# A change to a kernel

A Trainium2 kernel in raw Bass. Each change is traced through the code before it is run; then its result is given, and at the end why.

## The inputs

From the reference program:

~~~python
D_MODEL = 1024
BATCH = 1
SEQ = 256
DEPTH = 4
N_MIXERS = 3
N_SB = (DEPTH + 2) // 3
N_ML = (DEPTH + 1) // 3
N_MLA = DEPTH // 3
BLOCK_Q = 128
EPS = 1e-6
SB_HEADS = 16
SB_HEAD_DIM = D_MODEL // SB_HEADS
ML_HEADS = 8
ML_V_DIM = D_MODEL // ML_HEADS
ML_QK_DIM = ML_V_DIM // 2
ML_CHUNK = 64
ML_CONV = 4
ML_QK_COLS = 2 * ML_HEADS * ML_QK_DIM
ML_IN_COLS = ML_QK_COLS + 2 * D_MODEL + 2 * ML_HEADS
MLA_HEADS = 16
MLA_NOPE = 64
MLA_ROPE = 32
MLA_V = 64
MLA_Q_RANK = 384
MLA_KV_RANK = 256
MLA_IN_COLS = MLA_Q_RANK + MLA_KV_RANK + MLA_ROPE
ROPE_THETA = 10000.0
D_FF = 2816
kernel_name = 'interleaved_sb_mlstm_mla_macaron'
_drawn_inputs = setup_inputs
def setup_inputs(seed: int = 0) -> dict:
    key = jax.random.key(seed)
    ks = iter(jax.random.split(key, 32))
    D = D_MODEL
    def w(shape, fan_in):
        return jax.random.normal(next(ks), shape, jnp.float32) * (fan_in ** -0.5)
    def gain(shape):
        return 1.0 + 0.01 * jax.random.normal(next(ks), shape, jnp.float32)
    x = jax.random.normal(next(ks), (BATCH, SEQ, D), jnp.float32)
    positions = jnp.broadcast_to(jnp.arange(SEQ, dtype=jnp.int32)[None, :], (BATCH, SEQ))
    return {
        'x': x,
        'positions': positions,
        'ln_ffn1': gain((DEPTH, D)),
        'ffn1_wi': w((DEPTH, D, 2 * D_FF), D),
        'ffn1_wo': w((DEPTH, D_FF, D), D_FF),
        'ln_mix': gain((DEPTH, D)),
        'ln_ffn2': gain((DEPTH, D)),
        'ffn2_wi': w((DEPTH, D, 2 * D_FF), D),
        'ffn2_wo': w((DEPTH, D_FF, D), D_FF),
        'sb_w_in': w((N_SB, D, 3 * D), D),
        'sb_w_out': w((N_SB, D, D), D),
        'ml_w_in': w((N_ML, D, ML_IN_COLS), D),
        'ml_conv_w': w((N_ML, ML_CONV, ML_QK_COLS), ML_CONV),
        'ml_b_igate': 0.1 * jax.random.normal(next(ks), (N_ML, ML_HEADS), jnp.float32),
        'ml_b_fgate': jnp.linspace(3.0, 6.0, ML_HEADS, dtype=jnp.float32)[None, :]
                      + 0.1 * jax.random.normal(next(ks), (N_ML, ML_HEADS), jnp.float32),
        'ml_head_gain': gain((N_ML, ML_HEADS, ML_V_DIM)),
        'ml_w_out': w((N_ML, D, D), D),
        'mla_w_in': w((N_MLA, D, MLA_IN_COLS), D),
        'mla_g_q': gain((N_MLA, MLA_Q_RANK)),
        'mla_w_uq': w((N_MLA, MLA_Q_RANK, MLA_HEADS * (MLA_NOPE + MLA_ROPE)), MLA_Q_RANK),
        'mla_g_kv': gain((N_MLA, MLA_KV_RANK)),
        'mla_w_ukv': w((N_MLA, MLA_KV_RANK, MLA_HEADS * (MLA_NOPE + MLA_V)), MLA_KV_RANK),
        'mla_w_out': w((N_MLA, MLA_HEADS * MLA_V, D), MLA_HEADS * MLA_V),
        'ln_final': gain((D,)),
    }
def setup_inputs(seed=0):
    import zlib
    import numpy as np
    out = dict(_drawn_inputs(seed))
    spreads = {}
    factors = {'ln_ffn1': 6.359,
     'ln_mix': 4.24,
     'ln_ffn2': 7.535,
     'ml_b_igate': 64.0,
     'ml_head_gain': 64.0,
     'mla_g_q': 31.171,
     'mla_g_kv': 29.129,
     'ln_final': 31.772}
    for name, (base, spread) in spreads.items():
        noise = np.random.default_rng([zlib.crc32(name.encode()), seed]).standard_normal(out[name].shape)
        drawn = base * np.exp(spread * noise) if base else spread * noise
        out[name] = __import__('jax').numpy.asarray(drawn.astype(out[name].dtype))
    for name, factor in factors.items():
        out[name] = (out[name] * factor).astype(out[name].dtype)
    return out
~~~

## The kernel

This version passes the check below. Parts that the changes do not touch are left out, as marked.

~~~python
from contextlib import ExitStack
import concourse.bass as bass
from concourse import mybir
F32 = mybir.dt.float32
F32R = mybir.dt.float32r
BF16 = mybir.dt.bfloat16
I32 = mybir.dt.int32
ACT = mybir.ActivationFunctionType
ALU = mybir.AluOpType
AX = mybir.AxisListType.X
P = 128
SEQ = 256
TT = SEQ // P
D = 1024
KD = D // P
NCOL = 512
HALVES = D // NCOL
EPS = 1e-6
DEPTH = 4
D_FF = 2816
FC = 256
CHUNKS = D_FF // FC
RING = 3
PCOLS = 2048
# ... lines 25 to 27 left out
SB_SCALE = 64 ** -0.5
ML_HEADS = 8
ML_SCALE = 64 ** -0.5
MLA_HEADS = 16
NOPE, ROPE, VD = 64, 32, 64
# ... lines 33 to 38 left out
TWO_PI = 6.283185307179586
TWO_PI_PARTS = (6.28125, 0.0019350051879882812, 3.019916050561733e-07)
# ... lines 41 to 48 stand in the diff
GAIN_Q, GAIN_KV, GAIN_HEAD, CONV_W = 0, 3, 5, 13
N_GAINS_1 = 3 * DEPTH * KD
N_GAINS_2 = CONV_W + 4 * KD
# ... lines 52 to 57 left out
        self.tiles, self.cols, self.gain, self.sources = tiles, cols, gain, sources
# ... lines 59 to 75 left out
def trunk(nc, x, positions, ln_ffn1, ffn1_wi, ffn1_wo, ln_mix, ln_ffn2, ffn2_wi, ffn2_wo,
# ... lines 77 to 79 left out
    with ctx:
        def sb(name, shape, dt=F32):
            return ctx.enter_context(nc.sbuf_tensor(name, shape, dt))
        def sem(name):
            return ctx.enter_context(nc.semaphore(name))
        raw = sb("raw", [P, RING, PCOLS])
        whi = sb("whi", [P, RING, PCOLS], F32R)
        wlo = sb("wlo", [P, RING, PCOLS], F32R)
        h = sb("h", [P, TT, D])
        xT_hi = sb("xT_hi", [P, KD, SEQ], F32R)
        xT_lo = sb("xT_lo", [P, KD, SEQ], F32R)
# ... lines 91 to 94 left out
        y = sb("y", [P, TT, D])
        gains1 = sb("gains1", [P, N_GAINS_1])
# ... lines 97 to 105 stand in the diff
        rstd = sb("rstd", [P, TT])
        minus_half = sb("minus_half", [P, 16])
# ... lines 108 to 110 left out
        psum = ctx.enter_context(nc.psum_tensor("psum", [P, 8, NCOL], F32))
        def carve(start, *dims):
            n = 1
            for d in dims:
                n *= d
            assert start + n <= MIX_COLS, (start, n)
            v = mix[:, start:start + n]
            if len(dims) == 2:
                v = v.rearrange("p (a b) -> p a b", a=dims[0])
            if len(dims) == 3:
                v = v.rearrange("p (a b c) -> p a b c", a=dims[0], b=dims[1])
            return v, start + n
        stage, at0 = carve(0, TT, NCOL)
# ... lines 124 to 131 stand in the diff
        mo, at = carve(at, TT, D)
        g_rows, at = carve(at, 9, SEQ)
        g_i, g_f, g_t, g_F, g_a, g_em, g_one, g_min = (g_rows[0:ML_HEADS, j, :] for j in range(8))
        g_M = g_rows[:, 8, :]
        gate_raw, at = carve(at, SEQ)
        gate_in, at = carve(at, TT, 2 * ML_HEADS)
        gate_T, at = carve(at, 4, ML_HEADS)
        den, at = carve(at, TT, GROUP)
        mssq, at = carve(at, 2, TT * GROUP)
        mrms, at = carve(at, 2, TT * GROUP)
        sel, at = carve(at, ML_HEADS, P)
        ml_wt = mix[:, at:at + 3 * NCOL]
        q_in, at = carve(at, 4, 3 + SEQ)
        q_out, at = carve(at, 4, SEQ)
        ml_sw = mix[:, at:at + 3 * NCOL]
        k_in, at = carve(at, 4, 3 + SEQ)
        k_out, at = carve(at, 4, SEQ)
        conv_in, conv_out = (q_in, k_in), (q_out, k_out)
        lqT, at = carve(0, MLA_HEADS, SEQ)
        lkT, at = carve(at, MLA_HEADS, SEQ)
        lv, at = carve(at, TT, D)
        lq, at = carve(at, TT * GROUP, QK)
        lk, at = carve(at, TT * GROUP, QK)
        angle, at = carve(at, 4, HALF)
        turns, at = carve(at, 4, HALF)
        trig, at = carve(at, 4, HALF)
        inv_freq, at = carve(at, HALF)
        kr, at = carve(at, TT, ROPE)
        rope_tmp, at = carve(at, 4, TT * GROUP, HALF)
        pos_f, at = carve(at, TT)
        lssq, at = carve(at, 2, TT)
        lms, at = carve(at, 2, TT)
        lrms, at = carve(at, 2, TT)
        lmax, at = carve(at, 8)
        lneg, at = carve(at, 8)
        lsum, at = carve(at, 2, 8)
        linv, at = carve(at, 8)
        lc, _ = carve(at, TT, MLA_IN)
        l_px, at = carve(at, 3 * NCOL)
        l_pT, at = carve(at, 3 * NCOL)
# ... lines 172 to 174 left out
        lo_ready = sem("lo_ready")
        piece_used = sem("piece_used")
        proj_done = sem("proj_done")
        proj_read = sem("proj_read")
        silu_done = sem("silu_done")
        tr_done = sem("tr_done")
        tr_hi = sem("tr_hi")
        tr_read = sem("tr_read")
        acc_done = sem("acc_done")
        h_done = sem("h_done")
        ssq_done = sem("ssq_done")
        rstd_done = sem("rstd_done")
# ... lines 187 to 191 left out
        gains_ready = sem("gains_ready")
        y_ready = sem("y_ready")
# ... lines 194 to 199 stand in the diff
        abs_done = sem("abs_done")
# ... lines 201 to 209 stand in the diff
        gate_ln = sem("gate_ln")
        gate_m = sem("gate_m")
# ... lines 212 to 237 left out
        pool_chain = sem("pool_chain")
        final_done = sem("final_done")
# ... lines 240 to 246 stand in the diff
                s.index, s.piece0, s.block0, s.fill0, s.plain0, s.y0 = len(subs), pieces, blocks, fills, plains, ys
                if part != 1:
# ... lines 249 to 253 left out
                else:
                    s.kind, j = ("sb", "ml", "mla")[i % 3], i // 3
                    gain = GAIN_MIX + i * KD
# ... lines 257 to 263 stand in the diff
                        ps = [rows_piece(ml_w_in[j], 4 * a, 4, b * NCOL, NCOL, gain + 4 * a)
                              for b in range(6) for a in range(2)]
# ... lines 266 to 276 left out
                    s.out0 = pieces + len(ps)
                    ps += [rows_piece(w_out, 2 * a, 2, 0, D, None if head_gain is None else OWN + head_gain + 2 * a)
# ... lines 279 to 285 stand in the diff
                plains += s.n_plain
                s.norm_fill0 = fills - 4
# ... lines 288 to 293 left out
        def ffn_piece(s, role, c):
            if role == "C":
                return down_piece(s.wo, c)
            part = "AB".index(role)
# ... lines 298 to 309 left out
        def load(sp, p, m, c=0):
            slot = m % RING
            if not isinstance(c, int) or m + 3 * c >= RING:
                sp.wait_ge(lo_ready, m + 3 * c - (RING - 1))
            for a, b, ca, cb, src in p.sources:
                dst = raw[:, slot, 0:p.tiles * p.cols].rearrange("p (k n) -> p k n", k=p.tiles)[:, a:b, ca:cb]
# ... lines 316 to 329 left out
        def convert_dve(dve, p, m, c=0):
# ... lines 331 to 337 left out
            for k in range(p.tiles):
                r = slice(k * p.cols, (k + 1) * p.cols)
                last = dve.scalar_tensor_tensor(wlo[:, slot, r], raw[:, slot, r], gain_col(p.gain + k), hi[:, r],
# ... lines 341 to 350 left out
        def project(pe, slot, t, bank, k0, tiles, cols, first, last):
            for k in range(tiles):
                m = passes(pe, psum[:, bank, 0:cols], xT_hi[:, k0 + k, t * P:(t + 1) * P],
                           xT_lo[:, k0 + k, t * P:(t + 1) * P], slot, slice(k * cols, (k + 1) * cols),
                           first and k == 0, last and k == tiles - 1)
            return m
        def out_group(pe, slot, g, xh, xl, k0, first, last):
            t, nh = GROUPS[g]
# ... lines 359 to 362 left out
        def split_act(act, q, src, dst_hi):
            act.wait_ge(tr_done, q + 1)
            act.activation(dst_hi, src, ACT.Copy).then_inc(tr_hi, 1)
        def split_dve(dve, q, src, dst_hi, dst_lo):
            dve.wait_ge(tr_hi, q + 1)
            dve.tensor_tensor(dst_lo, src, dst_hi.bitcast(F32), ALU.subtract).then_inc(tr_read, 1)
        def fill_pe(pe, src, bank, t, nh):
            for j in range(4):
                m = pe.transpose(psum[:, bank, j * P:(j + 1) * P],
                                 src[:, t, nh * NCOL + j * P:nh * NCOL + (j + 1) * P], ident[:, :])
            m.then_inc(tr_done, 1)
        def fill_split(eng, q, bank, t, k0):
            src = psum[:, bank, :].rearrange("p (j n) -> p j n", j=4)
            hi, lo = (v[:, k0:k0 + 4, t * P:(t + 1) * P] for v in (xT_hi, xT_lo))
            if eng is nc.scalar:
                split_act(eng, q, src, hi)
            else:
                split_dve(eng, q, src, hi, lo)
# ... lines 381 to 397 stand in the diff
                if j == 0 and g in (1, 2):
                    converts(act, convert_act, g - 1)
# ... lines 400 to 406 stand in the diff
                t, nh = GROUPS[g]
                if g < 3:
                    dve.wait_ge(acc_done, 3 * (j - 1) + g + 1)
                else:
                    dve.wait_ge(piece_used, subs[j - 1].piece0 + subs[j - 1].n_pieces)
                hs = h[:, t, nh * NCOL:(nh + 1) * NCOL]
                dve.scalar_tensor_tensor(hs, psum[:, g, :], scale, hs, op0=ALU.mult, op1=ALU.add).then_inc(h_done, 1)
# ... lines 414 to 416 left out
                residual(2)
            if j == len(subs):
# ... lines 419 to 428 stand in the diff
            norm_split(dve, j, 3)
        def first_piece(pe, j):
# ... lines 431 to 447 stand in the diff
            pe.wait_ge(lo_ready, n + 1)
            for g in range(4):
                m = out_group(pe, n % RING, g, xh, xl, k0, False, True)
# ... lines 451 to 456 stand in the diff
            n0, b0, f0 = s.piece0, s.block0, s.fill0
            def up(m, c, part, banks):
                pe.wait_ge(lo_ready, m + 3 * c + 1)
                for t in range(TT):
                    i = project(pe, m % RING, t, banks[t], 4 * part, 4, 2 * FC, part == 0, part == 1)
                    if part and t == 0:
                        i.then_inc(proj_done, 1)
                i.then_inc(piece_used, 1)
            def hid_fill(c, q):
                pe.wait_ge(proj_read, 2 * (b0 + 1) + 2 * c)
# ... lines 467 to 472 left out
            def chunk(c, last=False):
# ... lines 474 to 485 left out
                i.then_inc(piece_used, 1)
            pe.wait_ge(tr_read, norm_fill0(s.index) + 4)
            up(n0 + 1, 0, 1, UP[0])
            chunk(1)
            with pe.Fori(2, CHUNKS - 1) as c:
# ... lines 491 to 499 stand in the diff
                for t in range(TT):
                    if t == 0:
                        act.wait_ge(proj_done, b0 + 1 + c)
                    else:
                        act.wait_ge(piece_used, n0 + 2 if isinstance(c, int) and c == 0 else n0 + 1 + 3 * c)
                    act.activation(silu[:, t, :], psum[:, banks[t], 0:FC], ACT.Silu,
                                   scale=rstd[:, t:t + 1]).then_inc(silu_done, 1)
# ... lines 507 to 519 left out
            act.wait_ge(rstd_done, 2 * (s.index + 1))
            gate(0, UP[0])
            chunk(1)
# ... lines 523 to 529 stand in the diff
            def product(c, banks):
                for t in range(TT):
                    dve.wait_ge(silu_done, 2 * CHUNKS * s.ffn + t + 1 + 2 * c)
                    dve.scalar_tensor_tensor(hid[:, t, :], psum[:, banks[t], FC:2 * FC], rstd[:, t:t + 1],
                                             silu[:, t, :], op0=ALU.mult, op1=ALU.mult).then_inc(proj_read, 1)
            def split(c):
                split_dve(dve, s.fill0 + c, psum[:, 6, :], hidT_views(hidT_hi), hidT_views(hidT_lo))
            def chunk(c, last=False):
                convert_dve(dve, ffn_piece(s, "C", c - 1), n0 + 1, c)
                split(c - 1)
                if last:
                    converts(dve, convert_dve, n0 + 3 * CHUNKS - 1)
                else:
# ... lines 543 to 549 stand in the diff
            converts(dve, convert_dve, n0 + 2, n0 + 3)
            dve.wait_ge(rstd_done, 2 * (s.index + 1))
            product(0, UP[0])
            chunk(1)
# ... lines 554 to 559 stand in the diff
            if t == 0:
                eng.wait_ge(proj_done, s.block0 + b + 1)
            else:
                eng.wait_ge(piece_used, s.piece0 + last + 1)
        def block_piece(pe, s, b, n, k0, first, last, between=None):
            m = s.piece0 + n
            p = piece_at(m)
            pe.wait_ge(lo_ready, m + 1)
# ... lines 568 to 576 left out
        def plain_fill(pe, s, f, bank, blocks_in, width):
            if f >= 2:
                pe.wait_ge(plain_read, s.plain0 + f - 1)
            for j, b in enumerate(blocks_in):
                i = pe.transpose(psum[0:width, bank, j * P:(j + 1) * P], b, ident[:, :])
            i.then_inc(plain_T, 1)
        def y_fill(pe, s, g, bank):
            pe.wait_ge(y_ready, s.y0 + g + 1)
            if g:
                pe.wait_ge(tr_read, s.norm_fill0 - 4 + g)
            for k in range(2):
                for t in range(TT):
                    i = pe.transpose(psum[:, bank, (k * TT + t) * P:(k * TT + t + 1) * P],
                                     y[:, t, (2 * g + k) * P:(2 * g + k + 1) * P], ident[:, :])
            i.then_inc(tr_done, 1)
        def y_split(eng, s, g, bank):
            hi, lo = (v[:, 2 * g:2 * g + 2, :].rearrange("p k n -> p (k n)") for v in (xT_hi, xT_lo))
            if eng is nc.scalar:
                split_act(eng, s.norm_fill0 - 4 + g, psum[:, bank, :], hi)
            else:
                split_dve(eng, s.norm_fill0 - 4 + g, psum[:, bank, :], hi, lo)
        def out_piece(pe, s, a, between={}):
# ... lines 599 to 608 left out
        def evacuate(dve, s, b, last, dst, scale=None):
            for t in range(TT):
                block_wait(dve, s, b, t, last)
                src = psum[:, pair(b)[t], 0:dst.shape[2]]
                if scale is None:
                    i = dve.tensor_scalar(dst[:, t, :], src, rstd[:, t:t + 1], None, ALU.mult)
                else:
                    i = dve.tensor_scalar(dst[:, t, :], src, rstd[:, t:t + 1], scale, ALU.mult, ALU.mult)
                i.then_inc(proj_read, 1)
        def scores_pe(pe, g, bank, k_T, q, start):
            fresh = set()
            shared_banks[0] += 1
            for hh, kt in ((2, 0), (1, 0), (0, 0), (1, 1), (0, 1), (3, 1), (2, 1), (3, 0)):
                rows, k = slice(64 * (hh % 2), 64 * (hh % 2) + 64), 2 * g + hh // 2
# ... lines 623 to 632 left out
        def mask_pe(pe, m, bank):
            for b in range(3):
                pe.matmul(psum[:, bank + b, :], ident_b[:, :], mask[:, 2 * m + (b // 2 if m == 2 else 1 - b // 2), :],
                          start=True, stop=False, skip_group_check=True)
        def banks3(bank):
# ... lines 638 to 829 stand in the diff
                block_piece(pe, s, b, n, 4 * ((n + 1) % 2), n % 2 == 1, n % 2 == 0, between)
            def gates():
                m = s.piece0 + 1
                pe.wait_ge(lo_ready, m + 1)
                for k in range(KD):
                    cols = slice(k * 2 * ML_HEADS, (k + 1) * 2 * ML_HEADS)
# ... lines 836 to 859 left out
            def transposes(part):
                pe.wait_ge(proj_read, 2 * (s.block0 + part + 1))
                for t in range(TT):
                    plain_fill(pe, s, 2 * part + t, 6 + t, [stage[:, t, j * P:(j + 1) * P] for j in range(4)], P)
# ... lines 864 to 874 left out
            def scores(g):
                pe.wait_ge(mqk_ready, 2)
                pe.wait_ge(wt_done, g + 1)
                scores_pe(pe, g, 0, mkT, mqT, True).then_inc(s_done, 1)
# ... lines 879 to 926 left out
            def conv(n):
                converts(act, convert_act, s.piece0 + n)
            def copies(part):
                for t in range(TT):
                    act.wait_ge(plain_T, s.plain0 + 2 * part + t + 1)
                    act.activation(conv_in[part][:, :, 3 + t * P:3 + (t + 1) * P],
                                   psum[:, 6 + t, :].rearrange("p (j n) -> p j n", j=4), ACT.Copy).then_inc(plain_read, 1)
# ... lines 934 to 998 left out
            def conv(n):
                converts(dve, convert_dve, s.piece0 + n)
            def evac(b, dst):
                evacuate(dve, s, b, 2 * b + 2, dst)
# ... lines 1003 to 1116 left out
        LT_SC, LT_AV = (0, 0, 4, 4), (3, 3, 7, 7)
# ... lines 1118 to 1231 left out
            def conv(n):
                converts(act, convert_act, s.piece0 + n)
# ... lines 1234 to 1238 left out
            def copies(f, dst, g):
                for t in range(TT):
                    act.wait_ge(plain_T, s.plain0 + f + t + 1)
                    act.activation(dst[0:QK, GROUP * g:GROUP * (g + 1), t * P:(t + 1) * P],
                                   psum[0:QK, 6 + t, :].rearrange("p (j n) -> p j n", j=4), ACT.Copy).then_inc(plain_read, 1)
# ... lines 1244 to 1309 left out
            def conv(n):
                converts(dve, convert_dve, s.piece0 + n)
# ... lines 1312 to 1471 left out
        def _(pool):
            chain = [0]
            def link(ins):
                chain[0] += 1
                ins.then_inc(pool_chain, 1)
                pool.wait_ge(pool_chain, chain[0])
            link(pool.memset(ident[:, :], 0.0))
            pool.affine_select(out=ident[:, :], in_=ident[:, :], compare_op=ALU.not_equal, fill=1.0, base=0,
                               pattern=[[-1, P]], channel_multiplier=1).then_inc(const_done, 1)
# ... lines 1481 to 1490 stand in the diff
                blocks4 = mask[:, 2 * m + 1, :].rearrange("p (a n) -> p a n", a=4)
                blocks2 = mask[:, 2 * m, :].rearrange("p (a b n) -> p a b n", a=2, b=2)
# ... lines 1493 to 1497 left out
            for j in range(len(subs) + 1):
                if j < len(subs) and "set_up" in MIXERS.get(subs[j].kind, {}):
                    MIXERS[subs[j].kind]["set_up"](pool, link)
                for t in range(TT):
                    pool.wait_ge(ssq_done, TT * j + t + 1)
# ... lines 1503 to 1508 stand in the diff
        def _(act):
# ... lines 1510 to 1514 left out
            for at, n, v in ((GAIN_Q, 3, mla_g_q), (GAIN_KV, 2, mla_g_kv)):
                act.dma_start(stage[at:at + n, 1, 0:P], v[0, :].rearrange("(k p) -> k p", p=P)).then_inc(par_loaded, 16)
            act.dma_start(stage[GAIN_HEAD:GAIN_HEAD + KD, 1, 0:P], ml_head_gain[0, :, :]).then_inc(par_loaded, 16)
# ... lines 1518 to 1525 left out
            act.wait_ge(gains_ready, 1)
            norm_act(act, 0)
            for s in subs:
                if s.kind == "ffn":
                    ffn_act(act, s)
                else:
                    MIXERS[s.kind]["act"](act, s, act_link)
# ... lines 1533 to 1539 stand in the diff
            chain = [0]
            def link(ins):
                chain[0] += 1
# ... lines 1543 to 1553 stand in the diff
                else:
# ... lines 1555 to 1557 left out
            for t in range(TT):
                dve.wait_ge(rstd_done, TT * len(subs) + t + 1)
                dve.scalar_tensor_tensor(y[:, t, :], h[:, t, :], rstd[:, t:t + 1], gain_row, op0=ALU.mult,
                                         op1=ALU.mult).then_inc(final_done, 1)
        @block.tensor
# ... lines 1563 to 1575 stand in the diff
                if s.kind == "ffn":
# ... lines 1577 to 1596 left out
~~~

## The check

Each version is built for the chip and then run in the instruction-level simulator with its race detector on. The run must end, and the outputs must be finite and agree with the reference within bounds. A version can fail by a data race, a semaphore race, a deadlock, NaN or inf, wrong values, a read of memory that it has not written, or a refusal by the build. The simulator fills memory that was never written with NaN and refuses most reads of bytes that still belong to an earlier tile. The race detector takes semaphore waits and drains, with what follows from them, as order. Queue order serves between TensorE's matmuls and transposes, except in the row-tile case below; on another engine it does not order a compute instruction's write after an earlier compute instruction's read, whatever the distance. It also counts as data races, when nothing orders them, two engines on one PSUM bank and 32-partition quadrant, reads included; two matmuls from different row tiles of one tiling mode into one bank and quadrant; and two Pool instructions in which different Q7 cores both read or both write the same 16 partitions, the cores being counted from each operand's start partition. A wait on an engine's compute instruction covers its earlier compute instructions. Most reads of SBUF or PSUM bytes last written under another tensor's name are refused, padding included.

## Change 1, to the kernel above

~~~diff
--- before.py
+++ after.py
@@ -41,8 +41,10 @@
 ROUND = 1.5 * 2.0 ** 23
 SIN_MAX = 3.1415925
 GROUP = 4
+ROW_KINDS = ('sb', '')
 KT0, KT1 = (0, NCOL, 2 * NCOL, 2 * NCOL + 256), (256, NCOL + 256, 384, NCOL + 384)
-GROUPS = [(t, nh) for t in range(TT) for nh in range(HALVES)]
+GROUPS = [(t, nh) for nh in range(HALVES) for t in range(TT)]
+FILL_BANK = (0, 1, 2, 7)
 UP = ((0, 1), (4, 5))
 OWN = 1000
 GAIN_FFN1, GAIN_MIX, GAIN_FFN2 = 0, DEPTH * KD, 2 * DEPTH * KD
@@ -97,9 +99,14 @@
         gains2 = sb("gains2", [P, N_GAINS_2])
         ident = sb("ident", [P, P])
         ident_b = sb("ident_b", [P, P], BF16)
-        neg_tri = sb("neg_tri", [P, P])
-        neg_ones = sb("neg_ones", [P, P])
-        ones = sb("ones", [P, 2])
+        tri_work = sb("tri_work", [P, 2, P])
+        neg_tri = sb("neg_tri", [P, P], F32R)
+        neg_ones = sb("neg_ones", [P, P], F32R)
+        sp_hi = sb("sp_hi", [P, 3 * NCOL], F32R)
+        sp_lo = sb("sp_lo", [P, 3 * NCOL], F32R)
+        ones = sb("ones", [P, P])
+        diag = sb("diag", [P, TT, P])
+        rows = sb("rows", [P, SEQ])
         mask = sb("mask", [P, 6, NCOL], BF16)
         ssq = sb("ssq", [P, TT])
         mean_sq = sb("mean_sq", [P, TT])
@@ -124,8 +131,7 @@
         qT, at = carve(at0, KD, SEQ)
         kT, at = carve(at, KD, SEQ)
         v_sb, at = carve(at, TT, D)
-        sb_e, at = carve(at, 2, 3 * NCOL)
-        sb_sp, at = carve(at, 2, 3 * NCOL)
+        sb_e, at = carve(at, 4, 3 * NCOL)
         mqT, at = carve(at0, 4, SEQ)
         mkT, at = carve(at, 4, SEQ)
         mv, at = carve(at, TT, D)
@@ -194,6 +200,9 @@
         plain_T = sem("plain_T")
         plain_read = sem("plain_read")
         pad_ready = sem("pad_ready")
+        diag_done = sem("diag_done")
+        rows_done = sem("rows_done")
+        rows_ready = sem("rows_ready")
         z_done = sem("z_done")
         even_done = sem("even_done")
         shared_banks = [0]
@@ -201,9 +210,10 @@
         exp_done = sem("exp_done")
         ln_done = sem("ln_done")
         sp_done = sem("sp_done")
+        sp_hi_done = sem("sp_hi_done")
+        sp_lo_done = sem("sp_lo_done")
         r_done = sem("r_done")
         w_done = sem("w_done")
-        av_done = sem("av_done")
         gate_moved = sem("gate_moved")
         gate_T_done = sem("gate_T_done")
         gate_abs = sem("gate_abs")
@@ -240,7 +250,7 @@
         gainrow_loaded = sem("gainrow_loaded")
         out_stored = sem("out_stored")
         subs, static = [], {}
-        pieces, blocks, fills, plains, ffns, sbs, ys = 0, 0, TT * HALVES, 0, 0, 0, 0
+        pieces, blocks, fills, plains, ffns, sbs, ys, row_sets = 0, 0, TT * HALVES, 0, 0, 0, 0, 0
         for i in range(DEPTH):
             for part in range(3):
                 s = Sub()
@@ -257,7 +267,7 @@
                     if s.kind == "sb":
                         cols = [D, 0, D + NCOL, NCOL, 2 * D, 2 * D + NCOL]
                         ps = [rows_piece(sb_w_in[j], 4 * a, 4, c, NCOL, gain + 4 * a) for c in cols for a in range(2)]
-                        s.n_blocks, s.n_plain, s.n_fills = 6, 8, 8
+                        s.n_blocks, s.n_plain, s.n_fills = 6, 0, 8
                         w_out, head_gain, s.inst = sb_w_out[j], None, sbs
                         sbs += 1
                     elif s.kind == "ml":
@@ -279,7 +289,9 @@
                            for a in range(4)]
                     s.n_pieces = len(ps)
                     static.update({pieces + n: p for n, p in enumerate(ps)})
-                    ys += 4
+                    ys += 0 if s.kind == "sb" else 4
+                s.rows0 = row_sets
+                row_sets += s.kind in ROW_KINDS
                 pieces += s.n_pieces
                 blocks += s.n_blocks
                 fills += s.n_fills
@@ -381,17 +393,14 @@
         def norm_fill0(j):
             return 0 if j == 0 else subs[j - 1].norm_fill0
         def norm_fill(pe, j, g):
-            q = norm_fill0(j) + g
             if j:
                 pe.wait_ge(h_done, 4 * (j - 1) + g + 1)
             else:
                 pe.wait_ge(x_loaded, 16 * TT)
-            if q >= 2:
-                pe.wait_ge(tr_read, q - 1)
-            fill_pe(pe, h, 7 - g % 2, *GROUPS[g])
+            fill_pe(pe, h, FILL_BANK[g], *GROUPS[g])
         def norm_split(eng, j, g):
             t, nh = GROUPS[g]
-            fill_split(eng, norm_fill0(j) + g, 7 - g % 2, t, 4 * nh)
+            fill_split(eng, norm_fill0(j) + g, FILL_BANK[g], t, 4 * nh)
         def norm_act(act, j):
             for g in range(4):
                 norm_split(act, j, g)
@@ -400,7 +409,7 @@
                 if g >= 2:
                     t = g - 2
                     if j:
-                        act.wait_ge(h_done, 4 * (j - 1) + 2 * t + 2)
+                        act.wait_ge(h_done, 4 * (j - 1) + 3 + t)
                     act.activation(y[:, t, :], h[:, t, :], ACT.Square, accum_out=ssq[:, t:t + 1]).then_inc(ssq_done, 1)
         def norm_dve(dve, j, scale):
             def residual(g):
@@ -419,10 +428,10 @@
                 residual(3)
                 return
             norm_split(dve, j, 0)
+            norm_split(dve, j, 1)
             if j:
                 residual(3)
-            norm_split(dve, j, 1)
-            if j == 0:
+            else:
                 converts(dve, convert_dve, 0)
             norm_split(dve, j, 2)
             converts(dve, convert_dve, subs[j].piece0 + 1)
@@ -431,17 +440,19 @@
             s, q = subs[j], norm_fill0(j)
             p = piece_at(s.piece0)
             slot = s.piece0 % RING
-            whole = p.tiles == KD
-            norm_fill(pe, j, 1)
             norm_fill(pe, j, 2)
             pe.wait_ge(lo_ready, s.piece0 + 1)
-            for t in range(TT):
-                if t:
-                    norm_fill(pe, j, 3)
-                pe.wait_ge(tr_read, q + 2 * t + (2 if whole else 1))
-                m = project(pe, slot, t, UP[0][t], 0, p.tiles, p.cols, True, whole)
-                if whole and t == 0:
-                    m.then_inc(proj_done, 1)
+            if s.kind == "sb":
+                pe.wait_ge(tr_read, q + 2)
+                m = turned_half(pe, s, 0, 0, 0)
+                norm_fill(pe, j, 3)
+                m = turned_half(pe, s, 0, 0, 1)
+            else:
+                for t in range(TT):
+                    if t:
+                        norm_fill(pe, j, 3)
+                    pe.wait_ge(tr_read, q + t + 1)
+                    m = project(pe, slot, t, UP[0][t], 0, p.tiles, p.cols, True, False)
             m.then_inc(piece_used, 1)
         def last_piece(pe, s, n, xh, xl, k0):
             j = s.index + 1
@@ -451,6 +462,7 @@
                 m.then_inc(acc_done if g < 3 else piece_used, 1)
                 if g == 2 and j < len(subs):
                     norm_fill(pe, j, 0)
+                    norm_fill(pe, j, 1)
             if j < len(subs):
                 first_piece(pe, j)
         def ffn_pe(pe, s):
@@ -491,9 +503,9 @@
                 chunk(c)
             chunk(CHUNKS - 1, last=True)
             pe.wait_ge(tr_read, f0 + CHUNKS)
-            last_piece(pe, s, n0 + 3 * CHUNKS - 1, xT_hi, xT_lo, 0)
-        def hidT_views(part):
-            return part[:, 0:FC // P, :].rearrange("p b n -> p (b n)")
+            last_piece(pe, s, n0 + 3 * CHUNKS - 1, xT_hi, xT_lo, 6)
+        def hidT_views(part, k0=0):
+            return part[:, k0:k0 + FC // P, :].rearrange("p b n -> p (b n)")
         def ffn_act(act, s):
             n0, b0 = s.piece0, s.block0
             def gate(c, banks):
@@ -523,7 +535,7 @@
             with act.Fori(2, CHUNKS - 1) as c:
                 chunk(c)
             chunk(CHUNKS - 1, last=True)
-            split_act(act, s.fill0 + CHUNKS - 1, psum[:, 6, :], hidT_views(xT_hi))
+            split_act(act, s.fill0 + CHUNKS - 1, psum[:, 6, :], hidT_views(xT_hi, 6))
             converts(act, convert_act, n0 + 3 * CHUNKS + 1)
         def ffn_dve(dve, s):
             n0, b0 = s.piece0, s.block0
@@ -543,7 +555,7 @@
                     convert_dve(dve, ffn_piece(s, "A", c + 1), n0 + 2, c)
                 product(c, UP[1])
                 if last:
-                    split_dve(dve, s.fill0 + c, psum[:, 6, :], hidT_views(xT_hi), hidT_views(xT_lo))
+                    split_dve(dve, s.fill0 + c, psum[:, 6, :], hidT_views(xT_hi, 6), hidT_views(xT_lo, 6))
                     converts(dve, convert_dve, n0 + 3 * CHUNKS)
                 else:
                     convert_dve(dve, ffn_piece(s, "B", c + 1), n0 + 3, c)
@@ -554,6 +566,13 @@
             with dve.Fori(2, CHUNKS - 1) as c:
                 chunk(c)
             chunk(CHUNKS - 1, last=True)
+        def rows_pe(pe, s, bank):
+            pe.wait_ge(diag_done, s.rows0 + 1)
+            pe.matmul(psum[:, bank, 0:SEQ], ones[:, :], diag[:, :, :].rearrange("p t n -> p (t n)"), start=True,
+                      stop=True).then_inc(rows_done, 1)
+        def rows_act(act, s, bank):
+            act.wait_ge(rows_done, s.rows0 + 1)
+            act.activation(rows[:, :], psum[:, bank, 0:SEQ], ACT.Copy).then_inc(rows_ready, 1)
         def pair(b):
             return UP[1 if b else 0]
         def block_wait(eng, s, b, t, last):
@@ -638,192 +657,223 @@
             return psum[:, bank:bank + 3, :].rearrange("p b n -> p (b n)")
         def magnitude(dve, dst, src):
             return dve.tensor_scalar(dst.bitcast(I32), src.bitcast(I32), 0x7FFFFFFF, None, ALU.bitwise_and)
-        SB_Z, SB_AV = (0, 0, 0, 4), (3, 7, 7, 7)
+        SB_Z, SB_AV, SB_PAIR = (0, 5, 0, 5), (0, 1, 5, 6), (3, 4)
+        def turned_half(pe, s, b, n, side):
+            m, k0 = s.piece0 + n, 4 * (n % 2)
+            for blk in range(2):
+                dst = psum[:, SB_PAIR[side], blk * SEQ:(blk + 1) * SEQ]
+                for k in range(4):
+                    c = k * NCOL + (2 * side + blk) * P
+                    for a, (w, v) in enumerate(((whi, xT_hi), (wlo, xT_hi), (whi, xT_lo))):
+                        i = pe.matmul(dst, w[:, m % RING, c:c + P], v[:, k0 + k, :],
+                                      start=k0 + k == 0 and a == 0 and blk == 0, stop=k0 + k == KD - 1 and a == 2,
+                                      skip_group_check=True)
+            return i
         def sb_pe(pe, s):
-            def transposes(b):
-                pe.wait_ge(proj_read, 2 * (s.block0 + b + 1))
-                for t in range(TT):
-                    plain_fill(pe, s, 2 * b + t, 6 + t, [stage[:, t, j * P:(j + 1) * P] for j in range(4)], P)
+            def turned(n, between=None):
+                b = n // 2
+                pe.wait_ge(lo_ready, s.piece0 + n + 1)
+                for side in range(2):
+                    if n % 2 == 0:
+                        pe.wait_ge(proj_read, 2 * (s.block0 + b) - 1 + side)
+                    i = turned_half(pe, s, b, n, side)
+                    if n % 2 and side == 0:
+                        i.then_inc(proj_done, 1)
+                    if side == 0 and between:
+                        between()
+                i.then_inc(piece_used, 1)
+            def plain(n):
+                b = n // 2
+                pe.wait_ge(lo_ready, s.piece0 + n + 1)
+                for t in range(TT):
+                    if n % 2 == 0:
+                        pe.wait_ge(proj_read, 2 * (s.block0 + b) - 1 + t)
+                    i = project(pe, (s.piece0 + n) % RING, t, SB_PAIR[t], 4 * (n % 2), 4, NCOL, n % 2 == 0, n % 2 == 1)
+                    if n % 2 and t == 0:
+                        i.then_inc(proj_done, 1)
+                i.then_inc(piece_used, 1)
             def scores(g):
-                pe.wait_ge(plain_read, s.plain0 + (4 if g < 2 else 8))
-                if g == 3:
-                    pe.wait_ge(proj_read, 2 * (s.block0 + 6))
-                elif g:
-                    pe.wait_ge(w_done, 4 * s.inst + g)
+                pe.wait_ge(proj_read, 2 * (s.block0 + (2 if g < 2 else 4)))
+                if g >= 2:
+                    pe.wait_ge(w_done, 4 * s.inst + g - 1)
                 mask_pe(pe, 0, SB_Z[g])
                 scores_pe(pe, g, SB_Z[g], kT, qT, False).then_inc(z_done, 1)
             def remainder(g):
-                bank, sp3 = SB_Z[g], sb_sp[:, g % 2, :]
-                pe.wait_ge(sp_done, 4 * s.inst + g + 1)
-                for b in range(3):
-                    pe.matmul(psum[:, bank + b, :], neg_tri[:, :], sp3[:, b * NCOL:(b + 1) * NCOL], start=False,
-                              stop=b == 2, skip_group_check=True)
-                for b in range(2):
-                    pe.matmul(psum[:, bank + b, P:SEQ], neg_ones[:, :], sp3[:, KT1[b]:KT1[b] + P],
-                              start=False, stop=True, skip_group_check=True)
-                i = pe.matmul(psum[:, bank + 2, :].rearrange("p (a n) -> p a n", a=2)[:, :, P:SEQ], neg_ones[:, :],
-                              sp3[:, 0:2 * NCOL].rearrange("p (a n) -> p a n", a=2)[:, :, KT1[2]:KT1[2] + P],
-                              start=False, stop=True, skip_group_check=True)
+                bank = SB_Z[g]
+                pe.wait_ge(sp_lo_done, 4 * s.inst + g + 1)
+                for sp3 in (sp_hi, sp_lo):
+                    for b in range(3):
+                        pe.matmul(psum[:, bank + b, :], neg_tri[:, :], sp3[:, b * NCOL:(b + 1) * NCOL], start=False,
+                                  stop=b == 2, skip_group_check=True)
+                    for b in range(2):
+                        pe.matmul(psum[:, bank + b, P:SEQ], neg_ones[:, :], sp3[:, KT1[b]:KT1[b] + P],
+                                  start=False, stop=True, skip_group_check=True)
+                    i = pe.matmul(psum[:, bank + 2, :].rearrange("p (a n) -> p a n", a=2)[:, :, P:SEQ], neg_ones[:, :],
+                                  sp3[:, 0:2 * NCOL].rearrange("p (a n) -> p a n", a=2)[:, :, KT1[2]:KT1[2] + P],
+                                  start=False, stop=True, skip_group_check=True)
                 i.then_inc(r_done, 1)
             def values(g):
-                w3 = sb_e[:, g % 2, :]
-                pe.wait_ge(w_done, 4 * s.inst + g + 1)
-                if g >= 2:
-                    pe.wait_ge(tr_read, s.norm_fill0 - 4 + g)
+                pe.wait_ge(w_done, 4 * s.inst + (3 if g < 2 else 4))
                 pe.wait_ge(proj_read, 2 * (s.block0 + (5 if g < 2 else 6)))
-                for t in range(TT):
-                    for hh in range(GROUP):
-                        c = (GROUP * g + hh) * 64
-                        dst = psum[:, SB_AV[g], (t * GROUP + hh) * 64:(t * GROUP + hh + 1) * 64]
-                        i = pe.matmul(dst, w3[:, KT0[hh] + t * P:KT0[hh] + (t + 1) * P], v_sb[:, 0, c:c + 64],
-                                      start=t == 0 and hh == 0, stop=t == 0, skip_group_check=True)
-                        if t:
-                            i = pe.matmul(dst, w3[:, KT1[hh]:KT1[hh] + P], v_sb[:, 1, c:c + 64],
-                                          start=False, stop=True, skip_group_check=True)
-                i.then_inc(av_done, 1)
-            def piece(n):
-                block_piece(pe, s, n // 2, n, 4 * (n % 2), n % 2 == 0, n % 2 == 1)
+                for p in range(2):
+                    for kt in range(TT):
+                        for odd in range(2):
+                            hh = 2 * p + odd
+                            c, w0 = (GROUP * g + hh) * 64, (KT0, KT1)[kt][hh]
+                            i = pe.matmul(psum[64 * odd:64 * odd + 64, SB_AV[g], p * SEQ + kt * P:(p + 1) * SEQ],
+                                          v_sb[:, kt, c:c + 64], sb_e[:, g, w0:w0 + SEQ - kt * P],
+                                          start=p == 0 and kt == 0, stop=kt == 1, skip_group_check=True)
+                i.then_inc(tr_done, 1)
             pe.wait_ge(tr_read, norm_fill0(s.index) + 4)
-            piece(1)
-            piece(2)
-            transposes(0)
-            piece(3)
-            piece(4)
-            transposes(1)
-            piece(5)
+            turned(1, lambda: rows_pe(pe, s, 0))
+            turned(2)
+            turned(3)
+            turned(4)
             scores(0)
-            piece(6)
-            transposes(2)
-            piece(7)
+            turned(5)
+            scores(1)
+            turned(6)
+            turned(7)
             remainder(0)
-            piece(8)
-            transposes(3)
-            scores(1)
-            piece(9)
-            piece(10)
+            plain(8)
+            scores(2)
             remainder(1)
+            plain(9)
+            scores(3)
+            plain(10)
+            remainder(2)
+            plain(11)
             values(0)
-            scores(2)
             values(1)
-            piece(11)
-            y_fill(pe, s, 0, 3)
-            y_fill(pe, s, 1, 7)
-            remainder(2)
-            scores(3)
-            pe.wait_ge(w_done, 4 * s.inst + 3)
+            remainder(3)
+            pe.wait_ge(tr_read, s.norm_fill0 - 4 + 2)
+            pe.wait_ge(proj_read, 2 * (s.block0 + 6))
             out_piece(pe, s, 0)
             values(2)
-            remainder(3)
-            y_fill(pe, s, 2, 7)
+            values(3)
             out_piece(pe, s, 1)
-            values(3)
-            out_piece(pe, s, 2, {1: lambda: y_fill(pe, s, 3, 7)})
+            out_piece(pe, s, 2)
             out_piece(pe, s, 3)
         def sb_act(act, s, link):
-            def copies(b):
-                pairs = slice(0, 4) if b < 2 else slice(4, 8)
-                for t in range(TT):
-                    act.wait_ge(plain_T, s.plain0 + 2 * b + t + 1)
-                    bank, cols = psum[:, 6 + t, :].rearrange("p (j n) -> p j n", j=4), slice(t * P, (t + 1) * P)
-                    act.activation((qT if b % 2 else kT)[:, pairs, cols], bank, ACT.Copy).then_inc(plain_read, 1)
             def log1p(g):
-                e = sb_e[:, g % 2, :]
+                e = sb_e[:, g, :]
                 act.wait_ge(abs_done, 4 * s.inst + g + 1)
                 act.activation(e, e, ACT.Exp, scale=-1.0).then_inc(exp_done, 1)
                 act.wait_ge(exp_done, 4 * s.inst + g + 1)
                 act.activation(e, e, ACT.Ln, bias=1.0).then_inc(ln_done, 1)
+            def softplus_high(g):
+                act.wait_ge(sp_done, 4 * s.inst + g + 1)
+                if g:
+                    act.wait_ge(r_done, 4 * s.inst + g)
+                act.activation(sp_hi[:, :], sb_e[:, g, :], ACT.Copy).then_inc(sp_hi_done, 1)
             def weights(g):
                 act.wait_ge(r_done, 4 * s.inst + g + 1)
-                act.activation(sb_e[:, g % 2, :], banks3(SB_Z[g]), ACT.Exp).then_inc(w_done, 1)
+                act.activation(sb_e[:, g, :], banks3(SB_Z[g]), ACT.Exp).then_inc(w_done, 1)
             def conv(n):
                 converts(act, convert_act, s.piece0 + n)
-            for n in (2, 3, 4):
+            conv(2)
+            act.preload_act_table_set("natural_log_exp_and_others")
+            rows_act(act, s, 0)
+            for n in (3, 4, 5, 6, 7):
                 conv(n)
-            act.preload_act_table_set("natural_log_exp_and_others")
-            copies(0)
-            conv(5)
-            conv(6)
-            copies(1)
-            conv(7)
+            log1p(0)
             conv(8)
-            log1p(0)
-            copies(2)
+            softplus_high(0)
+            log1p(1)
             conv(9)
+            conv(10)
             weights(0)
-            conv(10)
-            copies(3)
+            softplus_high(1)
             conv(11)
-            log1p(1)
+            weights(1)
+            log1p(2)
+            softplus_high(2)
             conv(12)
-            weights(1)
+            log1p(3)
             conv(13)
-            log1p(2)
-            y_split(act, s, 0, 3)
-            y_split(act, s, 1, 7)
+            weights(2)
+            softplus_high(3)
+            y_split(act, s, 0, SB_AV[0])
+            y_split(act, s, 1, SB_AV[1])
+            weights(3)
             conv(14)
-            weights(2)
-            log1p(3)
+            y_split(act, s, 2, SB_AV[2])
+            y_split(act, s, 3, SB_AV[3])
             conv(15)
-            weights(3)
-            y_split(act, s, 2, 7)
             conv(16)
-            y_split(act, s, 3, 7)
             conv(17)
         def sb_dve(dve, s, link):
-            def evac(b):
-                dst = stage if b < 4 else v_sb[:, :, (b - 4) * NCOL:(b - 3) * NCOL]
-                evacuate(dve, s, b, 2 * b + 1, dst, SB_SCALE if b in (1, 3) else None)
+            def evac_T(b, side):
+                block_wait(dve, s, b, side, 2 * b + 1)
+                src = psum[:, SB_PAIR[side], :].rearrange("p (a n) -> p a n", a=2)
+                k = 4 * (b // 2) + 2 * side
+                dst, r = (qT if b % 2 else kT)[:, k:k + 2, :], rows[:, :].unsqueeze(1).broadcast_to((P, 2, SEQ))
+                if b % 2:
+                    i = dve.scalar_tensor_tensor(dst, src, SB_SCALE, r, op0=ALU.mult, op1=ALU.mult)
+                else:
+                    i = dve.tensor_tensor(dst, src, r, ALU.mult)
+                i.then_inc(proj_read, 1)
+            def evac_v(b, t):
+                block_wait(dve, s, b, t, 2 * b + 1)
+                dve.tensor_scalar(v_sb[:, t, (b - 4) * NCOL:(b - 3) * NCOL], psum[:, SB_PAIR[t], :], rstd[:, t:t + 1], None,
+                                  ALU.mult).then_inc(proj_read, 1)
             def absolute(g):
                 dve.wait_ge(z_done, 4 * s.inst + g + 1)
-                magnitude(dve, sb_e[:, g % 2, :], banks3(SB_Z[g])).then_inc(abs_done, 1)
+                magnitude(dve, sb_e[:, g, :], banks3(SB_Z[g])).then_inc(abs_done, 1)
             def softplus(g):
                 dve.wait_ge(ln_done, 4 * s.inst + g + 1)
-                dve.scalar_tensor_tensor(sb_sp[:, g % 2, :], banks3(SB_Z[g]), 0.0, sb_e[:, g % 2, :],
-                                         op0=ALU.max, op1=ALU.add).then_inc(sp_done, 1)
-            def heads(g):
-                dve.wait_ge(av_done, 4 * s.inst + g + 1)
-                dve.tensor_copy(y[:, :, g * SEQ:(g + 1) * SEQ],
-                                psum[:, SB_AV[g], :].rearrange("p (t n) -> p t n", t=TT)).then_inc(y_ready, 1)
+                e = sb_e[:, g, :]
+                dve.scalar_tensor_tensor(e, banks3(SB_Z[g]), 0.0, e, op0=ALU.max, op1=ALU.add).then_inc(sp_done, 1)
+            def softplus_rest(g):
+                dve.wait_ge(sp_hi_done, 4 * s.inst + g + 1)
+                dve.tensor_tensor(sp_lo[:, :], sb_e[:, g, :], sp_hi[:, :].bitcast(F32), ALU.subtract).then_inc(sp_lo_done, 1)
             def conv(n):
                 converts(dve, convert_dve, s.piece0 + n)
             conv(2)
+            dve.wait_ge(rstd_done, 2 * (s.index + 1))
+            dve.wait_ge(rows_ready, s.rows0 + 1)
+            evac_T(0, 0)
             conv(3)
-            dve.wait_ge(rstd_done, 2 * (s.index + 1))
-            evac(0)
+            evac_T(0, 1)
             conv(4)
+            evac_T(1, 0)
             conv(5)
-            evac(1)
+            evac_T(1, 1)
             conv(6)
+            absolute(0)
             conv(7)
-            evac(2)
-            absolute(0)
+            evac_T(2, 0)
+            evac_T(2, 1)
+            absolute(1)
+            softplus(0)
             conv(8)
-            softplus(0)
+            softplus_rest(0)
+            softplus(1)
             conv(9)
-            evac(3)
+            evac_T(3, 0)
+            evac_T(3, 1)
             conv(10)
-            absolute(1)
+            softplus_rest(1)
+            absolute(2)
             conv(11)
-            evac(4)
-            softplus(1)
+            evac_v(4, 0)
+            softplus(2)
+            evac_v(4, 1)
+            absolute(3)
+            softplus_rest(2)
             conv(12)
-            heads(0)
-            absolute(2)
+            softplus(3)
             conv(13)
-            heads(1)
-            softplus(2)
-            evac(5)
-            y_split(dve, s, 0, 3)
-            y_split(dve, s, 1, 7)
+            evac_v(5, 0)
+            softplus_rest(3)
+            evac_v(5, 1)
+            y_split(dve, s, 0, SB_AV[0])
+            y_split(dve, s, 1, SB_AV[1])
             conv(14)
-            absolute(3)
-            softplus(3)
+            y_split(dve, s, 2, SB_AV[2])
+            y_split(dve, s, 3, SB_AV[3])
             conv(15)
-            heads(2)
-            y_split(dve, s, 2, 7)
-            heads(3)
             conv(16)
-            y_split(dve, s, 3, 7)
         def ml_pe(pe, s):
             def piece(n, between=None):
                 b = (n - 1) // 2
@@ -1481,10 +1531,11 @@
             pool.wait_ge(const_done, 1)
             pool.memset(minus_half[:, :], -0.5)
             pool.memset(ones[:, :], 1.0)
-            pool.memset(neg_ones[:, :], -1.0)
-            link(pool.memset(neg_tri[:, :], -1.0))
-            link(pool.affine_select(out=neg_tri[:, :], in_=neg_tri[:, :], compare_op=ALU.is_ge, fill=0.0, base=0,
+            link(pool.memset(tri_work[:, :, :], -1.0))
+            link(pool.affine_select(out=tri_work[:, 0, :], in_=tri_work[:, 0, :], compare_op=ALU.is_ge, fill=0.0, base=0,
                                     pattern=[[-1, P]], channel_multiplier=1))
+            pool.tensor_copy(neg_tri[:, :], tri_work[:, 0, :])
+            pool.tensor_copy(neg_ones[:, :], tri_work[:, 1, :])
             link(pool.tensor_copy(ident_b[:, :], ident[:, :]))
             link(pool.memset(mask[:, :, :], 0.0))
             for m, (base, mult, step) in enumerate(((0, -1, 1), (1, -1, 1), (1, 1, -1))):
@@ -1503,6 +1554,11 @@
                     link(pool.tensor_scalar(mean_sq[:, t:t + 1], ssq[:, t:t + 1], 1.0 / D, EPS, ALU.mult, ALU.add))
                     pool.tensor_tensor(rstd[:, t:t + 1], mean_sq[:, t:t + 1], minus_half[:, 0:1],
                                        ALU.pow).then_inc(rstd_done, 1)
+                if j < len(subs) and subs[j].kind in ROW_KINDS:
+                    pool.wait_ge(rstd_done, TT * (j + 1))
+                    for t in range(TT):
+                        i = pool.tensor_scalar(diag[:, t, :], ident[:, :], rstd[:, t:t + 1], None, ALU.mult)
+                    i.then_inc(diag_done, 1)
                 if j < len(subs) and "pool" in MIXERS.get(subs[j].kind, {}):
                     MIXERS[subs[j].kind]["pool"](pool, link)
         @block.scalar
@@ -1533,7 +1589,7 @@
                 if s.index + 1 < len(subs):
                     norm_act(act, s.index + 1)
             for t in range(TT):
-                act.wait_ge(h_done, 4 * len(subs) - 2 + 2 * t)
+                act.wait_ge(h_done, 4 * len(subs) - 1 + t)
                 act.activation(y[:, t, :], h[:, t, :], ACT.Square, accum_out=ssq[:, t:t + 1]).then_inc(ssq_done, 1)
         @block.vector
         def _(dve):
@@ -1543,11 +1599,11 @@
                 ins.then_inc(dve_chain, 1)
                 dve.wait_ge(dve_chain, chain[0])
             dve.wait_ge(par_T, 1)
-            dve.tensor_copy(gains1[:, :], psum[:, 0, 0:N_GAINS_1]).then_inc(gains_ready, 1)
+            dve.tensor_copy(gains1[:, :], psum[:, 4, 0:N_GAINS_1]).then_inc(gains_ready, 1)
             dve.wait_ge(gains_ready, 1)
             norm_dve(dve, 0, None)
             dve.wait_ge(par_T, 2)
-            dve.tensor_copy(gains2[:, :], psum[:, 2, 0:N_GAINS_2]).then_inc(gains_ready, 1)
+            dve.tensor_copy(gains2[:, :], psum[:, 5, 0:N_GAINS_2]).then_inc(gains_ready, 1)
             for s in subs:
                 if s.kind == "ffn":
                     ffn_dve(dve, s)
@@ -1563,13 +1619,14 @@
         def _(pe):
             pe.wait_ge(const_done, 1)
             pe.wait_ge(gains_loaded, 16 * 3)
-            pe.transpose(psum[:, 0, 0:N_GAINS_1], stage[0:N_GAINS_1, 0, 0:P],
+            pe.transpose(psum[:, 4, 0:N_GAINS_1], stage[0:N_GAINS_1, 0, 0:P],
                          ident[0:N_GAINS_1, 0:N_GAINS_1]).then_inc(par_T, 1)
             norm_fill(pe, 0, 0)
+            norm_fill(pe, 0, 1)
             pe.wait_ge(gains_ready, 1)
             first_piece(pe, 0)
             pe.wait_ge(par_loaded, 16 * 7)
-            pe.transpose(psum[:, 2, 0:N_GAINS_2], stage[0:N_GAINS_2, 1, 0:P],
+            pe.transpose(psum[:, 5, 0:N_GAINS_2], stage[0:N_GAINS_2, 1, 0:P],
                          ident[0:N_GAINS_2, 0:N_GAINS_2]).then_inc(par_T, 1)
             pe.wait_ge(const_done, 2)
             for s in subs:
~~~

### Trace

1. Hunks in order.
 - Constants: `GROUPS` goes nh-major; new `FILL_BANK = (0, 1, 2, 7)` and `ROW_KINDS`.
 - Buffers: `tri_work`, F32R `neg_tri`/`neg_ones`, `sp_hi`/`sp_lo`, wider `ones`, `diag`, `rows`. `sb_e` takes 4 slots and `sb_sp` goes.
 - Semaphores: `diag_done`, `rows_done`, `rows_ready`, `sp_hi_done` and `sp_lo_done` arrive; `av_done` goes.
 - Counts: sb has `n_plain` 0, no `ys`, and gains `rows0`.
 - Norm: fill banks change, the `tr_read` wait in `norm_fill` goes, Square waits change, and `norm_dve` puts split 1 before residual 3.
 - `first_piece` gets an sb branch with `turned_half`; `last_piece` fills groups 0 and 1 early.
 - FFN: the last hidden tile moves to xT tiles 6 and 7.
 - sb mixer: rewritten on banks 0-2, 5-7, pair (3, 4) and AV (0, 1, 5, 6).
 - Pool: constants and `diag`. Gains transposes move to banks 4 and 5.

2. Space in mix: the old carve was 2·1536 + 2·1536 = 6144 columns; the new one is 4·1536 = 6144. The end is unchanged.

3. Square: with nh-major groups, t=0 needs groups 0 and 2, t=1 needs 1 and 3. `4 * (j - 1) + 3 + t` gives the third and fourth `h_done`; the final wait `4 * len(subs) - 1 + t` does the same. Correct.

4. FFN first piece: fills 0 and 1 sit in banks 0 and 1, and `project` overwrites bank t. `pe.wait_ge(tr_read, q + t + 1)` covers split t. The DVE split waits on `tr_hi`, so ACT has read as well. That wait also covers xT tiles 0-3 of t. Closed there.

5. Does an early norm split overwrite xT while `last_piece` still reads it? Groups 0 and 1 write tiles 0-3, while the last piece now reads tiles 6 and 7 (`xT_hi, xT_lo, 6`). Groups 2 and 3 write tiles 4-7, but their transposes follow the last piece on the PE queue, where matmuls complete in program order. No overlap.

6. sb first piece, j = 1. PE queue: in `last_piece`, out groups 0, 1, 2, fill 0 (`h_done` ≥ 1), fill 1 (≥ 2), group 3 with `piece_used`. Then `first_piece`: `norm_fill(pe, j, 2)` waits `h_done` ≥ 3, then `lo_ready` ≥ piece0 + 1, then `pe.wait_ge(tr_read, q + 2)`, then `turned_half(pe, s, 0, 0, 0)`. That last call writes `psum[:, SB_PAIR[0], ...]`, which is bank 3.

7. Who last read bank 3? `residual(3)` reads `psum[:, g, :]` with g = 3, all 128 partitions, after `piece_used`. It ends with the fourth `h_done`. The question is which of PE's waits covers it.

8. DVE queue for j = 1: residuals through 2, `norm_split(dve, j, 0)` giving `tr_read` q+1, `norm_split(dve, j, 1)` giving q+2, and only then `residual(3)`. So `tr_read` ≥ q+2 is met before residual 3 starts. The order before the diff, split 0, residual 3, split 1, would have put it under q+2.

9. Could `lo_ready` cover it? The next sublayer's piece 0 is converted by `converts(dve, convert_dve, n0 + 3 * CHUNKS)` inside `ffn_dve`'s last chunk, before `norm_dve`. `h_done` ≥ 3 is residual 2. The wait for `h_done` ≥ 4 stands in `norm_fill(pe, j, 3)`, which is called after the side-0 `turned_half`. Nothing orders PE's write of bank 3 after DVE's read. The first matmul there has `start=True` and overwrites partial sums that the residual still needs. The Trainium skill's PSUM page says a TensorE write and a VectorE read on one bank and quadrant at once collide, and the chip does not arbitrate.

10. Is the overlap likely? Both sides are released close together: residual 3 needs `piece_used` of group 3, and PE after group 3 needs only fill 2, `tr_read` q+2 and converted weights. The same path recurs at the second sb sublayer.

11. Remaining sb schedule, for a deadlock met earlier. conv(n) needs piece n−3 used. Following DVE: evac_T(0,0) needs turned(1) side 0 and `rows_ready`. ACT reaches `rows_act` after conv(2), and PE issues `rows_pe` inside turned(1). Then absolute(0) follows scores(0); softplus(0) follows ACT's conv(7); rest(1) needs `softplus_high(1)`, which needs `r_done` 1 from remainder(0) after turned(7); absolute(3) follows scores(3) with `w_done` 2. Each is released. No cycle appears.

12. `sp_hi` reuse: `softplus_high(g)` waits `r_done` ≥ g. `sp_lo` follows through `sp_hi_done`. In-place `sb_e` goes abs, Exp, Ln, softplus, weights, each behind a semaphore. Closed.

13. `values`: two column halves of one bank each start on their own quadrants. For p = 1 the cleared bits make the first matmul overwrite. Bank 0 is rewritten by `out_piece(pe, s, 0)` only after `tr_read` +2; bank 3 there waits on `proj_read` 2·(block0 + 6). Layout gives feature (2g+p)·128 + 64·odd, as xT wants. In `turned_half`, block 1 without start overwrites cleared columns. Correct.

14. Gains: bank 5 is read by DVE before it converts pieces n0+2 and n0+3, whose `lo_ready` gates chunk 1 into banks 4 and 5. `diag` waits on `rstd_done`; `rows` is gated by `rows_ready`. Uses of `ones` in omitted lines are not visible.

15. Weighing: the one fault found is DVE's `residual(3)` read of bank 3 against the first `turned_half` write, present at the first sb sublayer on every build, with no wait between. Values may also be damaged, but the race detector should report the unordered pair first. The forecast is a data race.

Verdict before the run: it fails with a data race (chance of passing: 4 in 100).

### Result

The version failed with a data race.

~~~text
PsumBankConflict: PSUM bank conflict (core 0): PE WRITE(psum) and the earlier DVE READ(psum) both use PSUM bank 3, partitions 0-31, and nothing orders them: the earlier instruction is DVE instruction #148 and engine PE is only synchronized with DVE instructions through #147.
Prior Instruction I-2825 : DVE TensorScalarPtr wait:S[piece_used]>=33 out=[dt.float32@h_set+1536:[[2048, 128], [1, 512]]] in=[dt.float32@psum_set+1536:[[4096, 128], [1, 512]], 0.5, dt.float32@h_set+1536:[[2048, 128], [1, 512]]] op0=AluOpType.mult reverse0=False op1=AluOpType.add reverse1=False apply_transpose=False is_tensor_scalar_addr=False is_scalar_tensor_tensor=True is_tensor_tensor_scan=False negate_second_output=False  update:S[h_done]++1
Current Instruction I-4823 :  PE Matmult wait:S[tr_read]>=17 out=[dt.float32@psum_set+1536:[[4096, 128], [1, 256]]] in=[dt.float32r@xT_hi_set:[[2048, 128], [1, 256]], dt.float32r@whi_set:[[6144, 128], [1, 128]]] start_tensor_calc=True stop_tensor_calc=False tile_size=(128, 128) tile_position=(0, 0) 
~~~

## Trying a fix

Steps 7 to 9 found this fault. I-2825 is `residual(3)`, DVE instruction #148, reading bank 3; I-4823 is the first side-0 `turned_half` matmul. Its `tr_read` >= 17 reaches only #147. Side 1 in bank 4 can run first, leaving bank 3 behind `norm_fill(pe, j, 3)`.

~~~diff
--- before.py
+++ after.py
@@ -445,7 +445,7 @@
             if s.kind == "sb":
                 pe.wait_ge(tr_read, q + 2)
+                m = turned_half(pe, s, 0, 0, 1)
+                norm_fill(pe, j, 3)
                 m = turned_half(pe, s, 0, 0, 0)
-                norm_fill(pe, j, 3)
-                m = turned_half(pe, s, 0, 0, 1)
             else:
                 for t in range(TT):
~~~

Bank 3 is now written after `h_done` >= 4 * j, so after `residual(3)`. Bank 4 was last read by the FFN's final products, which precede the norm splits counted by `tr_read` q + 2. No count changes, both halves still precede `piece_used`, and the waited residual needs nothing issued later on PE. The remaining risk is a later fault in the rewritten mixer, or a use of `ones` in an omitted line, which the first stop hid. Chance of passing: 82 in 100.

The patched version passed the check.

The run confirms that putting the side-0 half behind `norm_fill(pe, j, 3)` removes the reported pair and that no other fault stops the check; the patched version was not run on a chip. It cures the fault by reordering alone and adds no wait. The bank 4 half can still overlap `residual(3)`. A wait for `h_done` >= 4 * j ahead of the first half would also serve, but would give up that overlap.

## Why change 1 failed

The rule comes from the message and the Trainium skill's PSUM page: a TensorE write and a VectorE read in one bank and quadrant must be ordered, and the hardware neither stalls nor arbitrates. A chip is exposed to the collision and to `start=True` overwriting unread sums. Before the change the first piece wrote banks 0 and 1, read by residuals 0 and 1, which PE's `h_done` waits covered.

The trace in hindsight. The forecast was right. Steps 6 to 9 decided it, and they hold; the place of the `h_done` >= 4 wait is read from the code. Step 13 is wrong in one clause: the two halves that each start are the partition halves chosen by `odd`, not column halves, and the p = 1 columns have no start. Step 8's residuals before split 0 lie partly in left-out lines; step 14 leaves uses of `ones` open for the same reason.

To carry over. When a change moves a matmul to another PSUM bank, or reorders the queue of another engine that uses its bank, find each other engine's last earlier access to that bank and quadrant and check that it is ordered before the matmul. A wait that covers that instruction or a later compute instruction of its engine serves; a wait that reaches only the instruction just ahead of it does not.
